# A change to a kernel

A Trainium2 kernel in raw Bass. Each change is traced through the code before it is run; then its result is given, and at the end why.

## The inputs

From the reference program:

~~~python
D_MODEL = 1024
BATCH = 1
SEQ = 1024
DEPTH = 1
DEC_BATCH = 8
DEC_SEQ = 4
PAST_LEN = 4096
PAGE_SIZE = 128
MIX_ATTN = D_MODEL // 2
N_HEADS = 8
HEAD_DIM = MIX_ATTN // N_HEADS
N_KV_HEADS = 2
GROUP = N_HEADS // N_KV_HEADS
CONV_CH = D_MODEL - MIX_ATTN
CONV_W = 31
CMP_BLOCK = 32
CMP_STRIDE = 16
CMP_HID = 2 * HEAD_DIM
SLC_BLOCK = 64
TOP_K = 16
WINDOW = 512
Q_BLOCK = 128
D_FF = 4 * D_MODEL
PLE_DIM = 256
Q_COLS = N_HEADS * HEAD_DIM
KV_COLS = 2 * N_KV_HEADS * HEAD_DIM
GATE_COLS = 3 * N_HEADS
CONV_COLS = 2 * CONV_CH
N_IN = Q_COLS + 3 * KV_COLS + GATE_COLS + CONV_COLS
EPS = 1e-6
NEG = -1e30
FORCE_BONUS = 1e4
kernel_name = "nsa_conformer_parallel_heads_step"
F32 = jnp.float32
~~~

The reference program's inputs, by name, type and shape:

~~~text
x_prompt: float32 [1, 1024, 1024]
x_sample: float32 [8, 4, 1024]
p_prompt: float32 [1, 1, 1024, 256]
p_sample: float32 [1, 8, 4, 256]
cache_cmp_kv: float32 [1, 320, 128, 2, 2, 64]
cache_slc_kv: float32 [1, 320, 128, 2, 2, 64]
cache_win_kv: float32 [1, 8, 512, 2, 2, 64]
state_conv: float32 [1, 8, 30, 512]
page_table: int32 [8, 32]
g_attn: float32 [1, 1024]
w_in: float32 [1, 1024, 2328]
w_cmp1: float32 [1, 2, 32, 64, 128]
w_cmp2: float32 [1, 2, 128, 64]
pe_cmp: float32 [1, 2, 32, 64]
conv_w: float32 [1, 31, 512]
conv_b: float32 [1, 512]
ln_conv_g: float32 [1, 512]
ln_conv_b: float32 [1, 512]
w_out: float32 [1, 1024, 1024]
g_mlp: float32 [1, 1024]
w_up: float32 [1, 1024, 4096]
w_down: float32 [1, 4096, 1024]
g_ple: float32 [1, 1024]
w_ple: float32 [1, 256, 1024]
w_ple_gate: float32 [1, 1024, 1024]
g_final: float32 [1024]
~~~

## The kernel

This version passes the check below. Parts that the changes do not touch are left out, as marked.

~~~python
from contextlib import ExitStack
import concourse.bass as bass
from concourse import mybir
ALU = mybir.AluOpType
ACT = mybir.ActivationFunctionType
AX_X = mybir.AxisListType.X
F32 = mybir.dt.float32
F32R = mybir.dt.float32r
I32 = mybir.dt.int32
ds = bass.ds
P = 128
D = 1024
KT = D // P
T = 1024
QB = T // P
B, NEW = 8, 4
SR = B * NEW
R = T + SR
NCH = 3
CH = R // NCH
PAST, PAGE = 4096, 128
NPG = PAST // PAGE
N_POOL = 320
H, KVH, G, DH = 8, 2, 4, 64
# ... lines 25 to 37 left out
EPS = 1e-6
# ... lines 39 to 44 left out
def after(eng, sem, n):
    if n > 0:
        eng.wait_ge(sem, n)
# ... lines 48 to 52 left out
    def at(self, name, shape, dtype, offset):
        return self.nc.alloc_sbuf_tensor_at(name, shape, dtype, offset=self.base + offset)
    def sem(self, name):
        s = self.nc.alloc_semaphore(name=name)
        self.sems.append(s)
        return s
# ... lines 59 to 70 left out
SMALL_OFF = VCS_OFF + 8 * K1
AREA = 58 * K1
def build_program(nc, a):
    with ExitStack() as ctx:
        c = Chip(nc, ctx)
        c.a = a
        small = [SMALL_OFF]
        def keep(name, shape, dtype=F32):
            n = 4
            for s in shape[1:]:
                n *= s
            off = small[0]
            small[0] += -(-n // 32) * 32
            assert small[0] <= AREA
# ... lines 85 to 91 stand in the diff
        c.slope = keep("slope", [P, H])
        c.qscale = keep("qscale", [P, PAIRS])
        c.neg_slope = keep("neg_slope", [P, H])
# ... lines 95 to 104 stand in the diff
        c.VcS = c.at("VcS", [P, 2, B, P], F32, VCS_OFF)
        front(c)
        c.clear_semaphores(c.stored)
        rest(c)
        return c
class Weights:
    def __init__(self, c, name, off, raw_slots=1, nk=KT, split_off=None):
        self.c, self.nk, self.raw_slots = c, nk, raw_slots
        self.raw = [c.at(f"{name}_raw{s}", [P, nk, P], F32, off + 512 * nk * s) for s in range(raw_slots)]
# ... lines 114 to 122 left out
    def load(self, sp, t, s, parts):
        rs = s % self.raw_slots
        after(sp, self.lo_ready, t - self.raw_slots + 1)
        for index, src in parts:
            sp.dma_start(self.raw[rs][index], src).then_inc(self.loaded[rs], 16)
    def split_hi(self, act, t, s, n_parts, nk=None):
# ... lines 129 to 133 left out
        self.c.nc.scalar.activation(self.hi[s][:, 0:nk, :], self.raw[rs][:, 0:nk, :], ACT.Copy).then_inc(self.hi_ready, 1)
# ... lines 135 to 139 left out
    def multiply(self, pe, t, s, ps, xhi, xlo, nk=None, before=None, between=None):
# ... lines 141 to 157 left out
def three(ap):
    return ap.rearrange("p (j n) -> p j n", n=CH)
# ... lines 160 to 173 left out
NR = QB + 1
# ... lines 175 to 202 left out
def front(c):
# ... lines 204 to 245 left out
    raw = [c.at(f"raw{s}", [P, 4, 8 * DH], F32, raw_at[s]) for s in range(4)]
# ... lines 247 to 266 left out
    c.S = [c.at(f"S{i}", [P, KVH, width_of(i)], F32, S_OFF + 2 * S_PLACE[i]) for i in range(2)]
# ... lines 268 to 295 left out
    zeroed, qb_ready, gate_kept, g_moved = c.sem("sampled_zeroed"), c.sem("qb_ready"), c.sem("gate_kept"), c.sem("gates_moved")
    alo_read, q_out, c.q_back = c.sem("a_lo_read"), c.sem("q_spilled"), c.sem("q_back")
    w1_late, w1_loaded, w1_hi, w1_lo, w2_loaded = c.sem("w1_late_loaded"), [c.sem("w1_loaded0"), c.sem("w1_loaded1")], c.sem("w1_hi"), c.sem("w1_lo"), c.sem("w2_loaded")
    raw_loaded = [[c.sem(f"raw_loaded_{queue}{s}") for s in range(4)] for queue in ("sp", "pool")]
# ... lines 300 to 309 left out
    with (nc.psum_tensor("ps_a", [P, 512], F32) as ps_a, nc.psum_tensor("ps_b", [P, 512], F32) as ps_b,
          nc.psum_tensor("ps_p1", [P, NCH, 512], F32) as ps1, nc.psum_tensor("ps_p0", [P, NCH, 512], F32) as ps0, nc.Block() as block):
        ps = (ps0, ps1)
        small = (ps_a, ps_b)
# ... lines 314 to 320 left out
        def load_quad(eng, engine_type, part, g):
# ... lines 322 to 333 left out
            if g == 0:
                pages = [cp_pages[n:n + 1] for n in range(4 * part, 4 * part + 4)]
            else:
# ... lines 337 to 339 left out
                pages = [cs_pages[ds(page, 1)] for page in at]
            for n, page in enumerate(pages):
                half, i = n % 2, 2 * part + n // 2
                eng.dma_start(raw[s][DH * half:DH * half + DH, i, :], page.rearrange("o q f -> (o q) f")).then_inc(raw_loaded[0 if g < 2 else part][s], 16)
        @block.sync
        def _(sp):
# ... lines 346 to 414 left out
            for e in range(3):
                sp.dma_start(c.gate_s[:, :, e], g_dram[e].rearrange("g p -> p g"), allow_slow_non_contiguous=True).then_inc(g_moved, 16)
            for g in range(7, 1 + NQD * B):
                load_quad(sp, mybir.EngineType.SP, 0, g)
            sp.wait_ge(relaid_ready, NQD * B)
# ... lines 420 to 424 left out
        def _(pool):
            nc.gpsimd.memset(c.ident[:], 0.0).then_inc(made, 1)
            nc.gpsimd.memset(c.ones[:], 1.0).then_inc(made, 1)
            nc.gpsimd.memset(c.eps[:], EPS).then_inc(made, 1)
# ... lines 429 to 440 left out
            nc.gpsimd.memset(c.QB[:], 0.0).then_inc(zeroed, 1)
# ... lines 442 to 448 left out
            pool.dma_start(c.pages[0:1, :], a["page_table"].rearrange("(o b) n -> o (b n)", o=1)).then_inc(pages_loaded, 16)
# ... lines 450 to 520 left out
        def _(act):
# ... lines 522 to 532 left out
            def high(r):
                n = n_rows(r)
                for half in range(2):
                    act.wait_ge(turned[half], aux(f"xn{r}") + 1)
                    nc.scalar.activation(Ahi[:, 4 * half:4 * half + 4, P * r:P * r + n], small[half][:, 0:4 * n].rearrange("p (k n) -> p k n", n=n),
                                         ACT.Copy).then_inc(x_hi, 1)
# ... lines 539 to 585 left out
            def silu(n, k):
                if n in SILU_UNITS and k % 2 == 1:
                    act.wait_ge(ln_scaled, NCH)
                    t = 2 * SILU_UNITS.index(n) + k // 2
                    nc.scalar.activation(c.y[:, t, :], c.y[:, t, :], ACT.Silu, bias=c.conv_v[:, 2, t:t + 1],
                                         scale=c.conv_v[:, 1, t:t + 1]).then_inc(ln_done, 1)
# ... lines 592 to 608 left out
            def rooted(r):
# ... lines 610 to 681 left out
            def gelu(n):
# ... lines 683 to 691 left out
                nc.scalar.activation(hid[:, n % 2, 0:w], ps_h[n % 2][:, 0:w], ACT.Gelu_apprx_tanh,
                                     bias=c.pe_bias[:, cc:cc + 1]).then_inc(gelu_done, 1)
# ... lines 694 to 958 left out
        def _(dve):
# ... lines 960 to 981 left out
            def scale(r):
# ... lines 983 to 1100 left out
            def keep(n):
                b, ch = UNITS[n]
                dve.wait_ge(l2_done, n + 1)
                head = slice(DH * (ch % 2), DH * (ch % 2) + DH)
                if b is None:
                    if ch == 0:
                        V_.tensor_copy(c.KcP[:], ps_o[n % 2][:, 0:64]).then_inc(l2_kept, 1)
                    else:
                        V_.tensor_copy(c.VcP[0:64, :], ps_o[n % 2][0:64, 0:P]).then_inc(l2_kept, 1)
                elif ch < 2:
                    V_.tensor_copy(c.KcS[head, b, :], ps_o[n % 2][head, 0:NC]).then_inc(l2_kept, 1)
                else:
                    V_.tensor_copy(c.VcS[:, :, b, head], ps_o[n % 2][:, 0:2 * DH].rearrange("p (f d) -> p f d", d=DH)).then_inc(l2_kept, 1)
            def norm(n):
                j, step = divmod(n - FIRST_NORM, 3)
                if 0 <= j < NCH:
                    part = slice(CH * j, CH * j + CH)
                    def added(x, at):
# ... lines 1119 to 1152 left out
            def value_weights_low(half):
                dve.wait_ge(w1_hi, 2 + half)
                js = slice(8 * half, 8 * half + 8)
                raw = (w1early[:], w1raw[1][:, js, :])[half]
# ... lines 1157 to 1257 left out
class NextNorm:
    def __init__(self, c, name, gain, x_ready, sq, before=0):
        self.c, self.gain, self.sq = c, gain, sq
        self.x_ready, self.before = x_ready, before
# ... lines 1262 to 1264 left out
        self.added = c.sem(f"{name}_sq_added")
    def act(self, act, j, s):
# ... lines 1267 to 1270 left out
        nc.scalar.activation(c.Ahi2[:, ds(j, 1), :].rearrange("p o r -> p (o r)"), x, ACT.Copy,
                             scale=c.gains[:, self.gain, ds(j, 1)]).then_inc(self.hi, 1)
# ... lines 1273 to 1290 left out
        self.summed, self.stat = c.sem(f"{name}_summed"), c.sem(f"{name}_stat")
# ... lines 1292 to 1345 left out
S_OFF = AREA + 76032
PT_OFF = S_OFF + 38400
RAW_OFF = AREA + 143616
# ... lines 1349 to 1355 left out
RAW_PLACE = (AREA + 8192, RAW_OFF, HIY_OFF, HIY_OFF + 8192, AREA)
def attend(c, ps):
    nc, a = c.nc, c.a
    S = c.S + [c.at(f"S{i}", [P, KVH, width_of(i)], F32, S_OFF + 2 * S_PLACE[i]) for i in range(2, QB)]
# ... lines 1360 to 1364 left out
    raw = [c.at(f"s_raw{s}", [P, 8, 256], F32, RAW_PLACE[s]) for s in range(5)]
# ... lines 1366 to 1403 left out
        at = branch_columns(i)
        return [(1, k, at[1][0] + P * k) for k in range(i + 1)] + [(2, k, at[2][0] + P * (k - w0)) for k in range(w0, i + 1)] + [(0, 0, 0)]
    BLOCKS = [blocks_of(i) for g, i in UNITS]
# ... lines 1407 to 1423 left out
        return next((z for z in range(NZ) if START[z] + after_start == st), None)
    def weighed_at(st):
        return next((z for z in range(NZ) if START[z] + (4 if place(z) == 0 else 3) == st), None)
    def chosen_at(st, after_start):
        return next((gr for gr in range(2) if CHOOSE[gr] + after_start == st), None)
    def joined_at(st, after_start):
        return next((gr for gr in range(2) if START[NQ + (NQ + 1) * gr] + after_start == st), None)
# ... lines 1431 to 1490 left out
    def on_sp(sp):
        for h in range(2 * NZ):
# ... lines 1493 to 1495 left out
            for bb in (2 * (h % 2), 2 * (h % 2) + 1):
# ... lines 1497 to 1499 left out
                else:
                    _, pages = nc.values_load_multi_w_load_instructions(
# ... lines 1502 to 1504 left out
    def on_pool(pool):
# ... lines 1506 to 1513 left out
        def bias(z):
# ... lines 1515 to 1539 left out
    def on_pe(pe):
        def bank(t):
# ... lines 1542 to 1565 left out
        def turn(k):
            n, b0 = groups[k]
            blocks = BLOCKS[n][b0:b0 + 2]
# ... lines 1569 to 1686 left out
    def on_act(act):
# ... lines 1688 to 1699 left out
        def bank(t):
            act.wait_ge(t_done, turn_no[t] + 1)
            return ps_T[:, turn_no[t] % 3, :]
        def keep(k):
            w = 2 * P * len(BLOCKS[groups[k][0]][groups[k][1]:groups[k][1] + 2])
            nc.scalar.activation(PTs[k % 4][:, 0:w], bank(("p", k))[:, 0:w], ACT.Copy).then_inc(kept[0], 1)
        def keep_keys(z, bb):
            nc.scalar.activation(KT_[bb][:], bank(("k", z, bb)), ACT.Copy).then_inc(kept[0], 1)
        def keep_weights(z):
            nc.scalar.activation(PTq[:].rearrange("p j r -> p (j r)"), bank(("q", z)), ACT.Copy).then_inc(kept[0], 1)
            if place(z) < 2:
                w = P * (3 if place(z) == 0 else 1)
                nc.scalar.activation(PTn[:].rearrange("p j r -> p (j r)")[:, 0:w], bank(("n", z))[:, 0:w], ACT.Copy).then_inc(kept[0], 1)
        def keep_o(n):
            g, i = UNITS[n]
            act.wait_ge(pv_done, n + 1)
            nc.scalar.activation(c.mixA[:, g, P * i:P * i + P], ps_O[:, 0:P], ACT.Copy).then_inc(o_kept, 1)
        def quad_exps(z):
# ... lines 1718 to 1720 left out
            if place(z) < 2:
                e = 1 - place(z)
                x = Snew[:, e, 0:SR]
                nc.scalar.activation(x, x, ACT.Exp, bias=shift, scale=slope, accum_out=part_sum[:, z % 2, 1:2]).then_inc(sx_done, 1)
            else:
                nc.scalar.activation(alpha[:, z % 2:z % 2 + 1], mx[:, place(z) - 1:place(z)], ACT.Exp, bias=shift, scale=slope).then_inc(sx_done, 1)
            nc.scalar.activation(Ss[z % 2][:], Ss[z % 2][:], ACT.Exp, bias=shift, scale=slope, accum_out=part_sum[:, z % 2, 0:1]).then_inc(sx_done, 1)
        late = []
        for n in range(NU):
            for j, share in enumerate(with_step(n)):
# ... lines 1731 to 1749 left out
                if gr is not None:
                    act.wait_ge(cmp_ready, gr + 1)
                    nc.scalar.activation(Pc[:], Pc[:], ACT.Exp, bias=nm[:, 2:3], scale=c.row_slope[:, 0:1], accum_out=csum[:, 0:1]).then_inc(cmp_exp, 1)
# ... lines 1753 to 1756 left out
                if k is not None:
                    if k == 0:
                        act.wait_ge(t_done, turn_no["o", NZ - 2] + 1)
                    nc.scalar.activation(c.y_hi[:, k, :], c.y[:, k, :], ACT.Copy).then_inc(c.mix_hi, 1)
# ... lines 1761 to 1764 left out
        for g in range(PAIRS):
# ... lines 1766 to 1768 left out
            nc.scalar.activation(c.mix_hi_part[:, g, :], c.mixA[:, g, :], ACT.Copy).then_inc(c.mix_hi, 1)
    def on_dve(dve):
        V_ = nc.vector
# ... lines 1772 to 1776 left out
        def bank(t):
# ... lines 1778 to 1808 left out
        def keep(k):
            w = 2 * P * len(BLOCKS[groups[k][0]][groups[k][1]:groups[k][1] + 2])
            V_.tensor_copy(PTs[k % 4][:, 0:w], bank(("p", k))[:, 0:w]).then_inc(kept[1], 1)
        def keep_keys(z, bb):
            V_.tensor_copy(KT_[bb][:], bank(("k", z, bb))).then_inc(kept[1], 1)
# ... lines 1814 to 1828 left out
        def choose(gr):
            V_.tensor_tensor(score[:, 0:64], bank(("i", gr))[:, 0:64], bonus[:, 0:64], ALU.add).then_inc(kept[1], 1)
# ... lines 1831 to 1936 left out
HID_OFF = AREA
# ... lines 1938 to 1951 left out
    with nc.psum_tensor("ps", [P, 8, 512], F32) as ps, nc.Block() as block:
# ... lines 1953 to 1972 left out
                on_dve(dve)
HALF = R // 2
HC = HALF // 2
# ... lines 1976 to 1982 stand in the diff
        def blocks(name, off, width):
            n = 4 * KH * width
            return (c.at(f"{name}_hi", [P, KH, width], F32R, off), c.at(f"{name}_lo", [P, KH, width], F32R, off + n),
                    c.at(f"{name}_sum", [P, KH, width], F32, off + n))
        self.a11 = blocks("a11", S_OFF, HALF)
# ... lines 1988 to 1994 stand in the diff
        self.s3_sum, self.s3_hi, self.s3_lo = c.sem("s3_sum"), c.sem("s3_hi"), c.sem("s3_lo")
        self.s1_part, self.s1_sum, self.s1_hi, self.s1_lo = c.sem("s1_part"), c.sem("s1_sum"), c.sem("s1_hi"), c.sem("s1_lo")
        self.s2_sum, self.s2_hi, self.s2_lo = c.sem("s2_sum"), c.sem("s2_hi"), c.sem("s2_lo")
        self.s4_sum, self.s4_hi, self.s4_lo = c.sem("s4_sum"), c.sem("s4_hi"), c.sem("s4_lo")
    def g(self, j):
        return self.c.gains[:, self.gain, j:j + 1]
    def x(self, j, half):
        return self.c.xT[:, j, HALF * half:HALF * half + HALF]
    def act(self, act, j):
        nc, m = self.c.nc, j // 2
        act.wait_ge(self.x_ready, j + 1)
        if j % 2:
            nc.scalar.activation(self.a2[0][:, m, :], self.c.xT[:, j, :], ACT.Copy, scale=self.g(j)).then_inc(self.hi, 1)
        else:
            nc.scalar.activation(self.a11[0][:, m, :], self.x(j, 0), ACT.Copy, scale=self.g(j)).then_inc(self.hi, 1)
        after(act, self.added, j - 1)
        nc.scalar.activation(self.sq[j % 2][:], self.c.xT[:, j, :], ACT.Square).then_inc(self.sq_ready, 1)
        if j % 2 == 0:
            act.wait_ge(self.s3_sum, m + 1)
            nc.scalar.activation(self.s3[0][:, m, :], self.s3[2][:, m, :], ACT.Copy, scale=self.g(j)).then_inc(self.s3_hi, 1)
    def dve(self, dve, j):
        V_, m = self.c.nc.vector, j // 2
# ... lines 2017 to 2024 left out
        V_.scalar_tensor_tensor(out=self.a11[1][:, m, :], in0=self.x(j, 0), scalar=self.g(j), in1=self.a11[0][:, m, :].bitcast(F32),
                                op0=ALU.mult, op1=ALU.subtract).then_inc(self.lo, 1)
        dve.wait_ge(self.s3_hi, m + 1)
        V_.scalar_tensor_tensor(out=self.s3[1][:, m, :], in0=self.s3[2][:, m, :], scalar=self.g(j), in1=self.s3[0][:, m, :].bitcast(F32),
                                op0=ALU.mult, op1=ALU.subtract).then_inc(self.s3_lo, 1)
    def pool(self, pool, j):
        c, nc = self.c, self.c.nc
        pool.wait_ge(self.sq_ready, j + 1)
        if j == 0:
            nc.gpsimd.tensor_tensor(c.rstd[:], self.sq[0][:], c.eps[:].to_broadcast([P, R]), ALU.add).then_inc(self.added, 1)
        else:
            pool.wait_ge(self.added, j)
            nc.gpsimd.tensor_tensor(c.rstd[:], c.rstd[:], self.sq[j % 2][:], ALU.add).then_inc(self.added, 1)
def out_projection(c, ps):
# ... lines 2039 to 2042 left out
    sq = [c.at(f"sq_o{s}", [P, R], F32, AREA + 33792 + 4224 * s) for s in range(2)]
    W = c.W_out
    N = HalfOperands(c, 1, W.free, sq)
    c.N_out = N
# ... lines 2047 to 2053 stand in the diff
        for t in range(KT):
            n = slice(t * P, t * P + P)
            W.load(sp, t, t % 2, [((slice(0, DH), slice(0, PAIRS)), heads[0, :, :, n]), ((slice(DH, P), slice(0, PAIRS)), heads[1, :, :, n]),
                                  ((slice(0, P), slice(PAIRS, KT)), conv[:, :, n])])
            if t == 1:
                sp.wait_ge(c.mix_lo, CT)
                sp.dma_start(c.xT[:, 0:CT, :].rearrange("p k r -> p (k r)"), c.x_spill[:, 0:CT * R]).then_inc(x_back, 16)
                sp.wait_ge(c.pv_done, c.n_units)
                sp.wait_ge(c.bank_kept[1], c.sampled_kept)
# ... lines 2063 to 2069 stand in the diff
            W.split_lo(pool, t, t % 2)
            N.pool(pool, t - 2)
        N.pool(pool, KT - 2)
# ... lines 2073 to 2077 left out
    def on_pe(pe):
        for t in range(KT):
# ... lines 2080 to 2087 left out
            for n, k in enumerate(K_ORDER):
                if t == 0:
                    pe.wait_ge(c.mix_lo, n + 1)
                for m, (w, x) in enumerate(((W.hi, hi), (W.hi, lo), (W.lo, hi))):
                    for j in range(NCH):
                        mm = nc.tensor.matmul(banks[t % 2][:, j, 0:CH], w[t % 2][:, k, :], x(k)[:, CH * j:CH * j + CH],
                                              start=(n == 0 and m == 0), stop=(n == KT - 1 and m == 2))
                if t == KT - 1 and n == CT - 1:
                    mm.then_inc(c.y_used, 1)
            mm.then_inc(W.done, 1)
    def add_rows(dve, t):
        dve.wait_ge(W.done, t + 1)
        nc.vector.tensor_tensor(three(c.xT[:, t, :]), banks[t % 2][:, :, 0:CH], three(c.xT[:, t, :]), ALU.add).then_inc(W.free, 1)
    def on_dve(dve):
        dve.wait_ge(x_back, 32)
        for t in range(KT - 1):
            add_rows(dve, t)
# ... lines 2105 to 2111 stand in the diff
NS_UP = len(PRODUCTS)
def hidden_up(c, ps):
# ... lines 2114 to 2126 stand in the diff
    t3, t2_part, t2, t4, t1 = c.sem("t3_made"), c.sem("t2_part"), c.sem("t2_made"), c.sem("t4_made"), c.sem("t1_made")
    p1_kept, p7_kept = c.sem("p1_kept"), c.sem("p7_kept")
    u2, u3, u4 = c.sem("u2_made"), c.sem("u3_made"), c.sem("u4_made")
# ... lines 2130 to 2141 stand in the diff
    def raw_there(eng, n):
        eng.wait_ge(raw_loaded[n % 2], 16 * (n // 2 + 1))
    def on_sp(sp):
        def pair(n):
# ... lines 2146 to 2149 left out
            else:
                sp.wait_ge(lo_ready, AT[n - 2, "p3"] + 1)
            sp.dma_start(raw[n % 2][:], up[:, :, 2 * P * n:2 * P * n + 2 * P]).then_inc(raw_loaded[n % 2], 16)
        def store(n, half):
# ... lines 2154 to 2157 left out
            sp.dma_start(c.h_dram[2 * n + half], (cs1, cs2)[half][:]).then_inc(h_stored[half], 16)
# ... lines 2159 to 2167 left out
        c.store_hidden = store
    def on_pool(pool):
# ... lines 2170 to 2175 left out
        def third(n):
            pool.wait_ge(p7_kept, n + 1)
            pool.wait_ge(u2, n + 1)
            after(pool, h_stored[0], 16 * n)
            nc.gpsimd.tensor_tensor(cs1[:, HALF:R], tmp2[:], tmp7[:], ALU.add).then_inc(u3, 1)
        def lower_right(n):
            pool.wait_ge(c12, n + 1)
            nc.gpsimd.tensor_tensor(cs2[:, HALF:R], cs2[:, HALF:R], tmp7[:], ALU.add).then_inc(c22, 1)
        for s in range(3):
            low(s)
        N.pool(pool, KT - 1)
# ... lines 2187 to 2193 stand in the diff
                lower_right(n)
        third(NP - 1)
        c.lower_right = lower_right
    def on_act(act):
        def high(s):
            n, kind = PRODUCTS[s]
            if s >= 4:
                act.wait_ge(done, s - 3)
            elif s < 2:
                act.wait_ge(before.done, KT - 1)
            else:
                act.wait_ge(before.done, KT)
            if kind in ("p1", "p2", "p3"):
                raw_there(act, n)
                src = block(n, int(kind != "p1"), int(kind == "p3"))
            elif kind == "p6":
                act.wait_ge(t2, n + 1)
                src = t2_neg[:]
            else:
                act.wait_ge({"p7": t3, "p4": t4, "p5": t1}[kind], n + 1)
                src = w_sum[s % 4][:]
# ... lines 2215 to 2222 stand in the diff
            nc.scalar.activation(two(tmp7[:]), region(n, "p7"), ACT.Copy).then_inc(p7_kept, 1)
        def square(n, half):
            act.wait_ge((r1, r2)[half], n + 1)
            x = (cs1, cs2)[half]
            nc.scalar.activation(x[:], x[:], ACT.Square).then_inc((h1, h2)[half], 1)
        def s1_part(m):
            nc.scalar.activation(N.s1[2][:, m, :], N.x(2 * m, 1), ACT.Copy, scale=N.g(2 * m)).then_inc(N.s1_part, 1)
        def operand_high(ops, made, ready, m):
            act.wait_ge(made, m + 1)
            nc.scalar.activation(ops[0][:, m, :], ops[2][:, m, :], ACT.Copy).then_inc(ready, 1)
# ... lines 2233 to 2267 stand in the diff
            n, kind = PRODUCTS[s - 4]
            if kind == "p1":
                keep_p1(n)
            elif kind == "p7":
                keep_p7(n)
            high(s)
            if kind == "p5" and n:
                square(n, 0)
            elif kind == "p2" and n >= 2:
                square(n - 1, 1)
        c.keep_p7, c.square_hidden = keep_p7, square
# ... lines 2279 to 2285 stand in the diff
                if first is not None:
                    first(k)
                for m in range(2):
                    for j in range(2):
                        nc.tensor.matmul(ps[:, bank + j, 0:HC], w_hi[s % 4][:, k, :], ops[m][:, k, c0 + HC * j:c0 + HC * j + HC],
                                         start=(k == 0 and m == 0), stop=False)
            pe.wait_ge(lo_ready, s + 1)
            for k in range(KH):
                for j in range(2):
                    mm = nc.tensor.matmul(ps[:, bank + j, 0:HC], w_lo[s % 4][:, k, :], ops[0][:, k, c0 + HC * j:c0 + HC * j + HC],
                                          start=False, stop=(k == KH - 1))
            mm.then_inc(done, 1)
        def mean_squares():
            pe.wait_ge(N.added, KT)
            pe.wait_ge(p7_kept, 1)
            pe.wait_ge(c11, 1)
            for j in range(NCH):
                mm = nc.tensor.matmul(ps[:, 2 + j, 0:CH], c.ones[:], c.rstd[:, CH * j:CH * j + CH], start=True, stop=True)
            mm.then_inc(summed, 1)
# ... lines 2305 to 2307 left out
        pe.wait_ge(N.s3_lo, KH)
        product(1)
        pe.wait_ge(before.free, KT)
        product(2, lambda k: pe.wait_ge(N.lo, 2 * k + 2))
        pe.wait_ge(c.o_kept, c.n_units)
# ... lines 2313 to 2321 stand in the diff
    def on_dve(dve):
        V_ = nc.vector
        def slot(n, kind):
            s = AT[n, kind]
# ... lines 2326 to 2332 left out
        def make_t3(n):
            raw_there(dve, n)
            V_.tensor_tensor(slot(n, "p7"), block(n, 1, 1), block(n, 0, 1), ALU.subtract).then_inc(t3, 1)
        def make_t2(n):
            raw_there(dve, n)
            if n:
                dve.wait_ge(lo_ready, AT[n - 1, "p6"] + 1)
# ... lines 2340 to 2342 left out
        def make_t4(n):
            dve.wait_ge(t2, n + 1)
            V_.tensor_tensor(slot(n, "p4"), block(n, 1, 0), t2_neg[:], ALU.add).then_inc(t4, 1)
        def make_t1(n):
            V_.tensor_tensor(slot(n, "p5"), block(n, 0, 1), block(n, 0, 0), ALU.subtract).then_inc(t1, 1)
        def upper_left(n):
# ... lines 2349 to 2360 stand in the diff
            after(dve, h_stored[1], 16 * n)
            V_.tensor_tensor(two(cs2[:, HALF:R]), region(n, "p5"), two(tmp2[:]), ALU.add).then_inc(u4, 1)
        def lower_left(n):
            dve.wait_ge(done, AT[n, "p4"] + 1)
            dve.wait_ge(u3, n + 1)
            V_.tensor_tensor(two(cs1[:, HALF:R]), region(n, "p4"), two(cs1[:, HALF:R]), ALU.add).then_inc(c21, 1)
        def upper_right(n):
            dve.wait_ge(done, AT[n, "p3"] + 1)
            dve.wait_ge(u4, n + 1)
            V_.tensor_tensor(two(cs2[:, 0:HALF]), region(n, "p3"), two(cs2[:, HALF:R]), ALU.add).then_inc(c12, 1)
        def rectify(n, half):
            if half == 0:
                dve.wait_ge(c11, n + 1)
# ... lines 2374 to 2378 left out
            V_.scalar_tensor_tensor(out=x, in0=x, scalar=0.0, in1=c.rstd[:] if n else x, op0=ALU.max, op1=ALU.mult).then_inc((r1, r2)[half], 1)
        def s1_sum(m):
            dve.wait_ge(N.s1_part, m + 1)
            x = N.s1[2][:, m, :]
            V_.scalar_tensor_tensor(out=x, in0=N.x(2 * m + 1, 1), scalar=N.g(2 * m + 1), in1=x, op0=ALU.mult, op1=ALU.add).then_inc(N.s1_sum, 1)
        def s2_sum(m):
            dve.wait_ge(N.s1_sum, m + 1)
            V_.scalar_tensor_tensor(out=N.s2[2][:, m, :], in0=N.x(2 * m, 0), scalar=N.g(2 * m), in1=N.s1[2][:, m, :],
                                    op0=ALU.mult, op1=ALU.subtract).then_inc(N.s2_sum, 1)
        def s4_sum(m):
            dve.wait_ge(N.s2_sum, m + 1)
            V_.scalar_tensor_tensor(out=N.s4[2][:, m, :], in0=N.x(2 * m + 1, 0), scalar=N.g(2 * m + 1), in1=N.s2[2][:, m, :],
                                    op0=ALU.mult, op1=ALU.add).then_inc(N.s4_sum, 1)
# ... lines 2392 to 2432 stand in the diff
        upper_right(0)
        make_t4(1)
        make_t1(1)
# ... lines 2436 to 2441 left out
        dve.wait_ge(inverse, NCH)
# ... lines 2443 to 2446 left out
        for n in range(2, NP):
# ... lines 2448 to 2451 left out
            make_t1(n)
            rectify(n - 1, 1)
            second(n)
            if n + 1 < NP:
# ... lines 2456 to 2459 left out
        c.last_pair = lower_left, rectify, fourth, upper_right
    c.up_done, c.up_lo, c.h_stored, c.consumed = done, lo_ready, h_stored, consumed
    return on_sp, on_pool, on_act, on_pe, on_dve
# ... lines 2463 to 2469 stand in the diff
def hidden_down(c, ps):
    nc, a = c.nc, c.a
    NF = FF // P
    Hhi = [c.at(f"Hhi{i}", [P, R], F32R, F_PLACE[i]) for i in range(NF)]
    Hlo = [c.at(f"Hlo{i}", [P, R], F32R, F_PLACE[i] + 4224) for i in range(NF)]
    Hraw = [c.at(f"Hraw{i}", [P, R], F32, F_PLACE[i] + 4224) for i in range(NF)]
    sq = [c.at(f"sq{s}", [P, R], F32, HID_OFF + 67584 + 4224 * s) for s in range(2)]
    down = a["w_down"].rearrange("o (k p) n -> p (o k) n", p=P)
    W = Weights(c, "wd", RAW_OFF, 2, KT, KCS_OFF)
    N = NextNorm(c, "m", 2, W.free, sq, N_DOWN - KT)
# ... lines 2480 to 2490 left out
    h_part, h_scaled, h_hi, h_lo = c.sem("h_part"), c.sem("h_scaled"), c.sem("h_hi"), c.sem("h_lo")
# ... lines 2492 to 2495 left out
    def on_sp(sp):
        def weights(t):
# ... lines 2498 to 2500 left out
            for i, f in enumerate(F_ORDER[F_FIRST[g]:F_FIRST[g] + GROUPS[g]]):
# ... lines 2502 to 2505 left out
            for i, f, n in runs:
                sp.dma_start(W.raw[t % 2][:, i:i + n, :], down[:, f:f + n, P * j:P * j + P]).then_inc(W.loaded[t % 2], 16)
        def hidden(i):
            f = F_ORDER[i]
            sp.wait_ge(c.h_stored[f % 2], 16 * (f // 2 + 1))
# ... lines 2511 to 2517 stand in the diff
            elif i < 24:
                sp.wait_ge(W.done, KT)
# ... lines 2520 to 2522 left out
        sp.wait_ge(c.up_lo, AT[NP - 2, "p3"] + 1)
        weights(0)
        weights(1)
        c.store_hidden(NP - 2, 0)
        hidden(0)
        hidden(1)
        c.store_hidden(NP - 2, 1)
        for i in range(2, 8):
            hidden(i)
# ... lines 2532 to 2541 stand in the diff
                sp.wait_ge(W.done, N_DOWN - KT)
                sp.dma_start(p_rows[:], a["p_prompt"].rearrange("o b (r p) f -> p (o b r) f", p=P)).then_inc(p_loaded, 16)
# ... lines 2544 to 2562 left out
    def on_act(act):
        def weights_high(t):
            nk = GROUPS[tiles[t][0]]
            act.wait_ge(W.loaded[t % 2], loaded_by(t))
            if t < 2:
                act.wait_ge(c.up_done, AT[NP - 1, ("p4", "p3")[t]] + 1)
            after(act, W.done, t - 1)
            nc.scalar.activation(W.hi[t % 2][:, 0:nk, :], W.raw[t % 2][:, 0:nk, :], ACT.Copy).then_inc(W.hi_ready, 1)
        def hidden_high(i):
# ... lines 2572 to 2574 left out
            nc.scalar.activation(Hhi[i][:], Hraw[i][:], ACT.Copy).then_inc(h_hi, 1)
        hidden_high(0)
        hidden_high(1)
        c.keep_p7(NP - 1)
        hidden_high(2)
        weights_high(0)
        hidden_high(3)
        c.square_hidden(NP - 1, 0)
# ... lines 2583 to 2592 stand in the diff
                N.act(act, t - 2 - (N_DOWN - KT), t % 2)
        for s in range(2):
            N.act(act, KT - 2 + s, s)
            lead.act(act, s)
    def on_pe(pe):
        def turn_p(q):
            if q == 0:
                pe.wait_ge(p_loaded, 32)
            after(pe, c.p_kept, q - 1)
# ... lines 2602 to 2607 left out
        for t, (g, j) in enumerate(tiles):
            if t == 0:
                pe.wait_ge(c.consumed["p7"], NP)
                pe.wait_ge(c.consumed["p4"], NP)
            elif t == 1:
                pe.wait_ge(c.consumed["p5"], NP)
                pe.wait_ge(c.consumed["p3"], NP)
# ... lines 2615 to 2623 left out
    def on_dve(dve):
        V_ = nc.vector
# ... lines 2626 to 2629 left out
        def scale_hidden(i):
            n = UNSCALED.index(i)
            dve.wait_ge(h_loaded[i % 8], 16 * (i // 8 + 1))
            V_.tensor_tensor(Hraw[i][:], Hraw[i][:], c.rstd[:], ALU.mult).then_inc(h_part, 1)
            dve.wait_ge(h_part, n + 1)
            V_.tensor_tensor(Hraw[i][:], Hraw[i][:], c.rstd[:], ALU.mult).then_inc(h_scaled, 1)
# ... lines 2636 to 2653 left out
        for t, (g, j) in enumerate(tiles):
# ... lines 2655 to 2663 left out
            V_.tensor_tensor(x, banks[t % 2][:, :, 0:CH], x, ALU.add).then_inc(W.free, 1)
# ... lines 2665 to 2674 left out
def embedding(c, ps):
# ... lines 2676 to 2681 left out
    rstd = c.at("rstd_ple", [P, R], F32, HID_OFF + 58880)
# ... lines 2683 to 2685 left out
    W, before, ssq, sq = c.W_ple, c.W_mlp, c.rstd, c.sq
# ... lines 2687 to 2698 left out
    TURN_BANKS, SUM_BANK = (1, 5, 3), 2
    LATE_BANKS = {6: 0, 7: 4, 8: 6}
# ... lines 2701 to 2734 left out
    def on_pool(pool):
        def add(n):
# ... lines 2737 to 2740 left out
            if n in (0, KT):
                if n == 0:
                    pool.wait_ge(rms.stat, NCH)
                nc.gpsimd.tensor_tensor(x, s, c.eps[:].to_broadcast([P, width(n)]), ALU.add).then_inc(ssq_added, 1)
# ... lines 2745 to 2755 left out
    def on_act(act):
        def high(t):
            last = max(n for n in range(NUSE) if USES[n][2] == t - 2)
            act.wait_ge(W.loaded[t % 2], 16 * (t // 2 + 1))
            act.wait_ge(g_done, last + 1)
            nc.scalar.activation(W.hi[t % 2][:], W.raw[t % 2][:], ACT.Copy).then_inc(W.hi_ready, 1)
# ... lines 2762 to 2765 left out
        def next_norm(n):
# ... lines 2767 to 2774 left out
            nc.scalar.activation(x, x, ACT.Copy, scale=c.gains[:, 3, r:r + 1]).then_inc(x_scaled, 1)
        def roots(part):
            for r0, r1, n in ((0, 6, P),) if part == 0 else ((6, QB, P), (QB, NR, SR)):
                act.wait_ge(stat, 1 if part == 0 else 5)
                nc.scalar.activation(rs[0:n, r0:r1], rs[0:n, r0:r1], ACT.Sqrt).then_inc(stat, 1)
        def row(r):
# ... lines 2781 to 2785 left out
            nc.scalar.activation(rows[r % 4][0:n, 0:512], ps[0:n, TURN_BANKS[2 * r % 3] if r < 6 else LATE_BANKS[r], :], ACT.Copy, scale=rs[0:n, r:r + 1]).then_inc(kept_a, 1)
        act.wait_ge(c.p_kept, 5)
        nc.scalar.activation(Phi[:], c.pT[:], ACT.Copy).then_inc(p_hi, 1)
        act.wait_ge(c.ple_loaded, 16)
        act.wait_ge(before.done, c.n_down)
        nc.scalar.activation(plw_hi[:], c.ple_raw[:], ACT.Copy).then_inc(plw_split, 1)
# ... lines 2792 to 2809 left out
    def on_pe(pe):
# ... lines 2811 to 2882 left out
        def turn_late(r, k):
            bank = LATE_BANKS[r] if k < 4 else TURN_BANKS[r - 6]
# ... lines 2885 to 2902 left out
    def on_dve(dve):
        V_ = nc.vector
        def gated(n):
            dve.wait_ge(g_done, n + 1)
            after(dve, x_added, n - 1)
            V_.tensor_tensor(cut(n, sg[n % 2][:, 0:width(n)]), pieces(n, gate_banks(n)), cut(n, rstd[:, columns(n)]), ALU.mult).then_inc(g_read, 1)
# ... lines 2909 to 2916 left out
        def stats(part):
            dve.wait_ge(stat_done, part + 1)
            blocks = ((0, 6, P),) if part == 0 else ((6, QB, P), (QB, NR, SR))
            for r0, r1, n in blocks:
                V_.tensor_scalar(rs[0:n, r0:r1], ps[0:n, SUM_BANK, r0:r1], 1.0 / D, EPS, ALU.mult, ALU.add).then_inc(stat, 1)
# ... lines 2922 to 2934 left out
        for n in range(NUSE):
            if n >= KT + 1 and n - 1 < KT + 6:
                t = n - 1
                dve.wait_ge(W.hi_ready, t + 1)
                V_.tensor_tensor(W.lo[t % 2][:], W.raw[t % 2][:], W.hi[t % 2][:].bitcast(F32), ALU.subtract).then_inc(W.lo_ready, 1)
# ... lines 2940 to 2976 left out
~~~

## The check

Each version is built for the chip and then run in the instruction-level simulator with its race detector on. The run must end, and the outputs must be finite and agree with the reference within bounds. A version can fail by a data race, a semaphore race, a deadlock, NaN or inf, wrong values, a read of memory that it has not written, or a refusal by the build. The simulator fills memory that was never written with NaN and refuses most reads of bytes that still belong to an earlier tile.

## Change 1, to the kernel above

~~~diff
--- before.py
+++ after.py
@@ -85,7 +85,6 @@
             return c.at(name, shape, dtype, off)
         c.ident = keep("ident", [P, P])
         c.ones = keep("ones", [P, P])
-        c.pages = keep("pages", [1, B * NPG], I32)
         c.gains = keep("gains", [P, 4, KT])
         c.conv_w = keep("conv_w", [P, CT, CW])
         c.conv_v = keep("conv_v", [P, 3, CT])
@@ -95,10 +94,13 @@
         c.neg_row_slope = keep("neg_row_slope", [P, 1])
         c.row_slope = keep("row_slope", [P, 1])
         c.pe_bias = keep("pe_bias", [P, 2])
+        c.gate_s = keep("gate_s", [P, 2, 3])
+        c.eps = keep("eps", [P, 1])
+        c.eps_col = keep("eps_col", [P, 1])
+        c.dead_off = small[0]
+        c.pages = keep("pages", [1, B * NPG], I32)
         c.gate_p = keep("gate_p", [P, QB, 3 * H])
-        c.gate_s = keep("gate_s", [P, 2, 3])
         c.QB = keep("QB", [P, B, 32])
-        c.eps = keep("eps", [P, 1])
         c.xT = c.at("xT", [P, KT, R], F32, XT_OFF)
         c.rstd = c.at("rstd", [P, R], F32, RSTD_OFF)
         c.KcS = c.at("KcS", [P, B, 256], F32, KCS_OFF)
@@ -1976,7 +1978,8 @@
 KH = KT // 2
 NP = FF // P // 2
 A2_OFF = S_OFF + 33792
-Z_OFF = AREA + 50688
+Z_OFF = AREA + 16896
+S2_OFF = AREA + 59136
 class HalfOperands:
     def __init__(self, c, gain, x_ready, sq):
         self.c, self.gain, self.sq, self.x_ready = c, gain, sq, x_ready
@@ -1988,7 +1991,7 @@
         self.s3 = blocks("s3", S_OFF + 16896, HALF)
         self.a2 = blocks("a2", A2_OFF, R)
         self.s1 = blocks("s1", AREA, HALF)
-        self.s2 = blocks("s2", AREA + 16896, HALF)
+        self.s2 = blocks("s2", S2_OFF, HALF)
         self.s4 = blocks("s4", AREA + 33792, HALF)
         self.hi, self.lo = c.sem("op_hi_ready"), c.sem("op_lo_ready")
         self.sq_ready, self.added = c.sem("op_sq_ready"), c.sem("op_sq_added")
@@ -2047,7 +2050,7 @@
     c.y_used = c.sem("y_used")
     heads = a["w_out"][0, 0:H * DH, :].rearrange("(e i d) n -> e d i n", e=KVH, d=DH)
     conv = a["w_out"][0, H * DH:, :].rearrange("(k p) n -> p k n", p=P)
-    zeroed = c.sem("zeroed")
+    zeroed = c.zeroed = c.sem("zeroed")
     banks = (ps[:, 0:3, :], ps[:, 4:7, :])
     def on_sp(sp):
         sp.wait_ge(c.t_done, c.slot_free)
@@ -2063,7 +2066,8 @@
                 sp.dma_start(c.xT[:, CT:KT, :].rearrange("p k r -> p (k r)"), c.x_spill[:, CT * R:KT * R]).then_inc(x_back, 16)
     def on_pool(pool):
         nc.gpsimd.memset(c.eps[:], 0.0).then_inc(zeroed, 1)
-        pool.wait_ge(zeroed, 1)
+        nc.gpsimd.memset(c.eps_col[:], EPS).then_inc(zeroed, 1)
+        pool.wait_ge(zeroed, 2)
         W.split_lo(pool, 0, 0)
         W.split_lo(pool, 1, 1)
         for t in range(2, KT):
@@ -2105,7 +2109,8 @@
             N.dve(dve, t)
     c.add_out_rows = add_rows
     return on_sp, on_pool, on_act, on_pe, on_dve
-FIRST_PRODUCTS = [(0, "p1"), (0, "p7"), (0, "p2"), (0, "p4"), (0, "p5"), (0, "p6"), (1, "p1"), (0, "p3")]
+FIRST_PRODUCTS = [(0, "p1"), (0, "p7"), (0, "p2"), (0, "p4"), (1, "p1"), (0, "p5"), (0, "p6"), (0, "p3")]
+FIRST_BANKS = (0, 1, 2, 3, 0, 1, 2, 0, 1, 3, 2)
 KINDS = ("p1", "p2", "p6", "p7", "p4", "p5", "p3")
 PRODUCTS = FIRST_PRODUCTS + [(n, kind) for n in range(1, NP) for kind in KINDS if (n, kind) != (1, "p1")]
 AT = {p: s for s, p in enumerate(PRODUCTS)}
@@ -2114,13 +2119,14 @@
     nc, a = c.nc, c.a
     N, before = c.N_out, c.W_out
     up = a["w_up"].rearrange("o (k p) n -> p (o k) n", p=P)
-    raw = [c.at(f"up_raw{s}", [P, KT, 2 * P], F32, (RAW_OFF, Z_OFF + 16832)[s]) for s in range(2)]
+    raw = [c.at(f"up_raw{s}", [P, KT, 2 * P], F32, (RAW_OFF, AREA + 50688)[s]) for s in range(2)]
     w_hi = [c.at(f"up_hi{s}", [P, KH, P], F32R, KCS_OFF + 2048 * s) for s in range(4)]
     w_lo = [c.at(f"up_lo{s}", [P, KH, P], F32R, KCS_OFF + 8192 + 2048 * s) for s in range(4)]
     w_sum = [c.at(f"up_sum{s}", [P, KH, P], F32, KCS_OFF + 8192 + 2048 * s) for s in range(4)]
     cs1, cs2 = c.at("cs1", [P, R], F32, Z_OFF), c.at("cs2", [P, R], F32, Z_OFF + 4224)
     t2_neg = c.at("t2_neg", [P, KH, P], F32, Z_OFF + 8448)
-    tmp1, tmp2, tmp7 = [c.at(f"tmp{n}", [P, HALF], F32, Z_OFF + 10496 + 2112 * i) for i, n in enumerate((1, 2, 7))]
+    tmp1 = [c.at(f"tmp1_{s}", [P, HALF], F32, (Z_OFF + 10496, c.dead_off)[s]) for s in range(2)]
+    tmp2, tmp7 = [c.at(f"tmp{n}", [P, HALF], F32, Z_OFF + 12608 + 2112 * i) for i, n in enumerate((2, 7))]
     c.h_dram = nc.dram_tensor("hidden", [FF // P, P, R], F32, kind="Internal").ap()
     raw_loaded = [c.sem(f"up_raw_loaded{s}") for s in range(2)]
     hi_ready, lo_ready, done = c.sem("up_hi_ready"), c.sem("up_lo_ready"), c.sem("up_done")
@@ -2130,12 +2136,16 @@
     c11, c21, c12, c22 = c.sem("c11_made"), c.sem("c21_made"), c.sem("c12_made"), c.sem("c22_made")
     r1, r2, h1, h2 = c.sem("r1_made"), c.sem("r2_made"), c.sem("h1_made"), c.sem("h2_made")
     h_stored = [c.sem("h1_stored"), c.sem("h2_stored")]
-    summed, mean_ready, rooted, inverse = c.sem("n1_summed"), c.sem("n1_mean"), c.sem("n1_root"), c.sem("n1_inverse")
+    summed, rooted, inverse = c.sem("n1_summed"), c.sem("n1_root"), c.sem("n1_inverse")
     consumed = {"p1": p1_kept, "p2": c11, "p6": u2, "p7": p7_kept, "p4": c21, "p5": u4, "p3": c12}
     def block(n, row, col):
         return raw[n % 2][:].rearrange("p (k e) f -> p k e f", e=2)[:, :, row, P * col:P * col + P]
+    def bank_of(s):
+        return 2 * (FIRST_BANKS[s] if s < len(FIRST_BANKS) else s % 4)
+    def product_before(s):
+        return next(x for x in range(s - 1, -1, -1) if bank_of(x) == bank_of(s))
     def region(n, kind):
-        bank = 2 * (AT[n, kind] % 4)
+        bank = bank_of(AT[n, kind])
         return ps[:, bank:bank + 2, 0:HC]
     def two(ap):
         return ap.rearrange("p (j n) -> p j n", n=HC)
@@ -2187,7 +2197,9 @@
         low(3)
         for s in range(4, NS_UP):
             n, kind = PRODUCTS[s - 4]
-            if kind == ("p7" if n else "p6"):
+            if s == AT[0, "p6"] + 3:
+                third(0)
+            elif kind == "p7" and n:
                 third(n)
             low(s)
             if kind == "p3":
@@ -2215,8 +2227,9 @@
             nc.scalar.activation(w_hi[s % 4][:], src, ACT.Copy).then_inc(hi_ready, 1)
         def keep_p1(n):
             act.wait_ge(done, AT[n, "p1"] + 1)
-            after(act, u2, n)
-            nc.scalar.activation(two(tmp1[:]), region(n, "p1"), ACT.Copy).then_inc(p1_kept, 1)
+            after(act, u2, n - 1)
+            after(act, c11, n - 1)
+            nc.scalar.activation(two(tmp1[n % 2][:]), region(n, "p1"), ACT.Copy).then_inc(p1_kept, 1)
         def keep_p7(n):
             act.wait_ge(done, AT[n, "p7"] + 1)
             after(act, c22, n)
@@ -2233,35 +2246,35 @@
         s1_high = lambda m: operand_high(N.s1, N.s1_sum, N.s1_hi, m)
         s2_high = lambda m: operand_high(N.s2, N.s2_sum, N.s2_hi, m)
         s4_high = lambda m: operand_high(N.s4, N.s4_sum, N.s4_hi, m)
+        high(0)
+        high(1)
         act.wait_ge(c.y_used, 1)
         for m in range(3):
             s1_part(m)
-        high(0)
         for m in range(3):
             s1_high(m)
-        high(1)
+        for m in range(3):
+            s2_high(m)
         high(2)
         N.act(act, KT - 1)
         s1_part(3)
         high(3)
         keep_p1(0)
+        s1_high(3)
+        s2_high(3)
+        keep_p7(0)
         high(4)
-        s2_high(0)
-        keep_p7(0)
-        s2_high(1)
-        s2_high(2)
-        s1_high(3)
+        act.wait_ge(N.added, KT)
+        for m in range(KH):
+            s4_high(m)
         high(5)
-        s2_high(3)
         high(6)
-        s4_high(0)
+        act.wait_ge(summed, 1)
+        act.wait_ge(c.zeroed, 2)
+        nc.scalar.activation(three(c.rstd[:]), ps[:, 2:2 + NCH, 0:CH], ACT.Sqrt, bias=c.eps_col[:, 0:1], scale=1.0 / D).then_inc(rooted, 1)
         high(7)
-        for m in range(1, KH):
-            s4_high(m)
+        keep_p1(1)
         high(8)
-        act.wait_ge(mean_ready, 1)
-        nc.scalar.activation(c.rstd[:], c.rstd[:], ACT.Sqrt).then_inc(rooted, 1)
-        keep_p1(1)
         high(9)
         high(10)
         for s in range(11, NS_UP):
@@ -2279,7 +2292,7 @@
     def on_pe(pe):
         def product(s, first=None):
             n, kind = PRODUCTS[s]
-            bank = 2 * (s % 4)
+            bank = bank_of(s)
             ops, c0 = {"p1": (N.a11, 0), "p2": (N.a2, 0), "p4": (N.a2, HALF), "p7": (N.s3, 0), "p5": (N.s1, 0), "p6": (N.s2, 0), "p3": (N.s4, 0)}[kind]
             pe.wait_ge(hi_ready, s + 1)
             for k in range(KH):
@@ -2313,9 +2326,9 @@
         product(3)
         mean_squares()
         for s in range(4, NS_UP):
-            n, kind = PRODUCTS[s - 4]
+            n, kind = PRODUCTS[product_before(s)]
             if s == 5:
-                pe.wait_ge(mean_ready, 1)
+                pe.wait_ge(rooted, 1)
             pe.wait_ge(consumed[kind], n + 1)
             made = {(0, "p5"): N.s1_lo, (0, "p6"): N.s2_lo, (0, "p3"): N.s4_lo}.get(PRODUCTS[s])
             product(s, made and (lambda k: pe.wait_ge(made, k + 1)))
@@ -2349,12 +2362,12 @@
             dve.wait_ge(done, AT[n, "p2"] + 1)
             dve.wait_ge(p1_kept, n + 1)
             after(dve, h_stored[0], 16 * n)
-            V_.tensor_tensor(two(cs1[:, 0:HALF]), region(n, "p2"), two(tmp1[:]), ALU.add).then_inc(c11, 1)
+            V_.tensor_tensor(two(cs1[:, 0:HALF]), region(n, "p2"), two(tmp1[n % 2][:]), ALU.add).then_inc(c11, 1)
         def second(n):
             dve.wait_ge(done, AT[n, "p6"] + 1)
             dve.wait_ge(p1_kept, n + 1)
             after(dve, u3, n)
-            V_.tensor_tensor(two(tmp2[:]), region(n, "p6"), two(tmp1[:]), ALU.add).then_inc(u2, 1)
+            V_.tensor_tensor(two(tmp2[:]), region(n, "p6"), two(tmp1[n % 2][:]), ALU.add).then_inc(u2, 1)
         def fourth(n):
             dve.wait_ge(done, AT[n, "p5"] + 1)
             dve.wait_ge(u2, n + 1)
@@ -2392,41 +2405,35 @@
         def operand_low(ops, high, ready, m):
             dve.wait_ge(high, m + 1)
             V_.tensor_tensor(ops[1][:, m, :], ops[2][:, m, :], ops[0][:, m, :].bitcast(F32), ALU.subtract).then_inc(ready, 1)
-        def mean_square():
-            dve.wait_ge(summed, 1)
-            V_.tensor_scalar(three(c.rstd[:]), ps[:, 2:2 + NCH, 0:CH], 1.0 / D, EPS, ALU.mult, ALU.add).then_inc(mean_ready, 1)
         def invert(j):
             dve.wait_ge(rooted, 1)
             x = c.rstd[:, CH * j:CH * j + CH]
             V_.reciprocal(x, x).then_inc(inverse, 1)
-        dve.wait_ge(c.y_used, 1)
+        make_t3(0)
         for m in range(3):
             s1_sum(m)
-        make_t3(0)
+        for m in range(3):
+            s2_sum(m)
+        for m in range(3):
+            operand_low(N.s1, N.s1_hi, N.s1_lo, m)
+        c.add_out_rows(dve, KT - 1)
         make_t2(0)
-        c.add_out_rows(dve, KT - 1)
         make_t4(0)
-        s2_sum(0)
-        s2_sum(1)
         N.dve(dve, KT - 1)
-        make_t1(0)
-        s2_sum(2)
         s1_sum(3)
         s2_sum(3)
-        for m in range(KH):
-            operand_low(N.s1, N.s1_hi, N.s1_lo, m)
+        operand_low(N.s1, N.s1_hi, N.s1_lo, 3)
         upper_left(0)
-        mean_square()
         for m in range(KH):
             s4_sum(m)
+        make_t1(0)
+        for m in range(KH):
             operand_low(N.s2, N.s2_hi, N.s2_lo, m)
+        for m in range(KH):
+            operand_low(N.s4, N.s4_hi, N.s4_lo, m)
         second(0)
-        operand_low(N.s4, N.s4_hi, N.s4_lo, 0)
-        operand_low(N.s4, N.s4_hi, N.s4_lo, 1)
         lower_left(0)
         fourth(0)
-        operand_low(N.s4, N.s4_hi, N.s4_lo, 2)
-        operand_low(N.s4, N.s4_hi, N.s4_lo, 3)
         make_t2(1)
         make_t3(1)
         rectify(0, 0)
@@ -2463,7 +2470,7 @@
 GROUPS = (8, 8, 8, 4, 4)
 F_FIRST = (0, 8, 16, 24, 28)
 F_ORDER = tuple(range(2, 10)) + (0, 1) + tuple(range(10, FF // P))
-F_PLACE = ([S_OFF + 8448 * i for i in range(8)] + [AREA + 8448 * i for i in range(8)] + [S_OFF + 8448 * i for i in range(8)]
+F_PLACE = ([S_OFF + 8448 * i for i in range(8)] + [AREA + 8448 * i for i in (0, 1, 4, 5, 6, 7, 2, 3)] + [S_OFF + 8448 * i for i in range(8)]
            + [AREA + 8448 * i for i in (0, 1, 5, 6, 2, 3, 4, 7)])
 UNSCALED = (F_ORDER.index(0), F_ORDER.index(1))
 N_DOWN = len(GROUPS) * KT
@@ -2511,7 +2518,7 @@
             if i < 8:
                 sp.wait_ge(c.up_done, AT[NP - 1, "p1" if i < 2 else "p7" if i < 4 else "p4"] + 1)
             elif i < 16:
-                sp.wait_ge(c.up_done, AT[NP - 1, "p5" if i < 10 else "p6" if i < 12 else "p3"] + 1)
+                sp.wait_ge(c.up_done, AT[NP - 1, "p5" if i < 10 else "p3"] + 1)
                 if i >= 14:
                     for half in range(2):
                         sp.wait_ge(c.h_stored[half], 16 * NP)
@@ -2532,10 +2539,11 @@
         weights(2)
         c.store_hidden(NP - 1, 0)
         weights(3)
-        c.store_hidden(NP - 1, 1)
         for t, (g, j) in enumerate(tiles):
             if t >= 4:
                 weights(t)
+            if t == 4:
+                c.store_hidden(NP - 1, 1)
             if ahead(g, j) is not None:
                 hidden(ahead(g, j))
             if t == N_DOWN - KT + 2:
@@ -2583,10 +2591,11 @@
         for i in range(4, 8):
             hidden_high(i)
         weights_high(1)
-        c.square_hidden(NP - 1, 1)
         for t, (g, j) in enumerate(tiles):
             if t >= 2:
                 weights_high(t)
+            if t == 3:
+                c.square_hidden(NP - 1, 1)
             if ahead(g, j) is not None:
                 hidden_high(ahead(g, j))
             if t - 2 >= N_DOWN - KT:
~~~

### Trace

1. Hunks in order.
- Small tensors: `c.pages` moves; `gate_s` and `eps` move up; `eps_col` is new; `c.dead_off` is the offset where pages, gate_p and QB start.
- `Z_OFF` goes to AREA+16896; s2 goes to `S2_OFF` = AREA+59136.
- Out projection: `c.zeroed` is exported, with a second memset and a wait for 2.
- `FIRST_PRODUCTS` is reordered; `FIRST_BANKS` is added.
- up_raw1 goes to AREA+50688; tmp1 becomes two slots.
- `mean_ready` is removed; `bank_of` and `product_before` are added.
- Pool: `third(0)` at s=9. ACT: `keep_p1` waits change, the lead-in order changes, and Sqrt now reads PSUM.
- PE: bank, consumer and `rooted` waits. DVE: lead-in order, `mean_square` and the `y_used` wait removed.
- Down: `F_PLACE`, the wait for i<16, the last store at t=4, the last square at t=3.

2. Small space. Visible rows: ident 512, ones 512, pages 1024, gains 128, conv_w 512, conv_v 64, six of 32, gate_p 768, gate_s 32, QB 1024, eps 32, which is 4800; eps_col makes 4832. `VCS_OFF`, on which SMALL_OFF rests, is not printed. xT 33792, rstd 4224, KcS 8192 and VcS 8192 sum to 54400, and if packed from 0 they leave 59392-54400 = 4992. Growth is 32 bytes. The dead area is 1024+768+1024 = 2816, and tmp1_1 takes 2112, so it stays clear of `eps`, `eps_col` and `gate_s`, which sit below.

3. Is the dead area really dead? Its first write is `keep_p1(1)`, which waits for done≥5. Product 4 follows `mean_squares`, whose `pe.wait_ge(c11, 1)` needs DVE's `upper_left(0)`, queued after all of DVE's attention work. Pages are read for attention's page loads, before out projection can finish. Nothing printed reads these tensors later.

4. Area layout, bytes from AREA: s1 0-16896; Z: cs1 16896, cs2 21120, t2_neg 25344, tmp1_0 27392, tmp2 29504, tmp7 31616-33728; s4 33792-50688; raw1 50688-58880; s2 59136-76032, and S_OFF starts at 76032. No two overlap. sq_o (33792-42240) lies under s4's hi half. ACT's new `act.wait_ge(N.added, KT)` precedes every `s4_high`, and Pool's eighth add means both sq slots were read. s4's sum half starts at 42240, clear of sq.

5. Old tenants. Z is first written by `make_t2(0)`, after `add_out_rows(KT-1)` and so after `W.done` 8, or by `keep_p1(0)` after up product 0, which follows out projection on PE. That is safe for whatever PE read there. s2 is riskier: `s2_sum(0..2)` and `s2_high(0..2)` run when only `y_used` is known, through `s1_part` → `s1_sum` → `s2_sum`. If AREA+59136 held the attention half's operands, PE's last tile would still be reading them. HIY_OFF and the mix offsets are left out. The old s2 waited for `add_out_rows(KT-1)`, and the new one goes exactly 16896 (one y operand) below S_OFF, which fits y_hi living there. Open, not shown.

6. raw1 similarly moves to 50688-58880, loaded by `pair(1)`, whose wait is in left-out lines. Old Z at that place was first written only after `W.done` 8. Whether the left-out wait covers the new bytes cannot be told.

7. Does removing DVE's `y_used` wait expose `make_t3(0)`? It writes up_sum1 at KCS_OFF+10240. DVE has already passed `add_rows(KT-2)`, which waits for `W.done` 7, the same value `high(0)` and `high(1)` require for slots 0 and 1.

8. Banks. Products: 0 p1, 1 p7, 2 p2, 3 p4, 4 p1(1), 5 p5, 6 p6, 7 p3, 8 p2(1), 9 p6(1), 10 p7(1), 11 p4(1), 12 p5(1), 13 p3(1), 14 p1(2). Bank pairs: 0,1,2,3,0,1,2,0,1,3,2,3,0,1,2. Predecessors: 4→0, 5→1, 6→2, 7→4 (p1_kept≥2), 8→5 (u4), 9→3 (c21), 10→6 (u2), 11→9 (u2≥2), 12→7 (c12), 13→8 (c11≥2), 14→10, 15→11. Each is the true last user. A middle trip, s=18, gives 14, the s-4 rule again.

9. `mean_squares` writes banks 2, 3 and 4 after `p7_kept` 1 and `c11` 1. Sqrt reads them. Product 5 (banks 2,3) waits for `rooted`, and product 6 (4,5) comes behind it on PE. Product 4 uses 0,1 only. ACT writes `rstd` after `summed`, so PE's read is finished; `invert` waits for `rooted`.

10. Sqrt operands: scale 1/D and bias `eps_col[:, 0:1]`, a [P,1] pointer. The Trainium skill states ACTIVATE as func(scale*in+bias) with such pointers, and ScalarE may read PSUM. `eps_col` is written by Pool; `c.zeroed` reaching 2 needs both memsets, and ACT waits for 2.

11. Deadlock, lead-in. `high(1)` needs t3: DVE's first item. `s1_high(0..2)`, then `s2_high(0..2)`, need sums that DVE issues with no later ACT input. DVE's `operand_low` s1 follows `s1_hi`. `high(2)` needs `W.done` 8. `N.act(7)` needs `add_out_rows(7)`, which DVE reaches. `high(3)` needs t4, before `N.dve(7)` on DVE. `keep_p7(0)` needs product 1; `s2_high(3)` needs `s2_sum(3)`, before `upper_left(0)`. `N.added` 8: Pool does low(0..2), then the eighth add, before low(3). `s4_high` needs `upper_left(0)`, hence product 2, whose high(2) and low(2) are earlier. `high(5)` needs `make_t1(0)`, which follows only `s4_sum`. The wait for `summed` has p7_kept, c11 and added all met earlier. No cycle.

12. Second stretch. `second(0)` needs product 6; `third(0)` sits before low(9), after low(8), which needs `high(8)`, behind `keep_p1(1)` (done≥5). `lower_left(0)` needs u3 from that. Product 7 needs p1_kept 2, issued after `high(7)`. Product 8 needs `fourth(0)`. Product 11 needs `second(1)`; its exact place on DVE is left out, but it depends on product 9 only.

13. tmp1 reuse: `keep_p1(n)` waits for u2 and c11 ≥ n-1, the two readers of pair n-2, the same slot. Correct for n=2: both ≥1.

14. DVE in-place order, for the values: `s4_sum` reads s2's sum for every m before `operand_low(N.s2)` overwrites it, and `s2_sum` reads s1's sum before `operand_low(N.s1)`. The reads that follow writes carry waits (`s1_sum`, `s2_sum`).

15. Down. i=8,9 lie in s1 (p5); i=10-13 cover 33792-67584, that is s4, raw1 and part of s2, all behind p3, the last product; i=14,15 cover Z, behind p3 and both `h_stored` at 16*NP. `store_hidden(NP-1, 1)` now goes out at t=4. If `ahead` gives 8+j, `hidden(14)` is at t=6, after the store. The square at t=3 follows `weights_high(3)`, which needs W.done 2; tile 1 needs u4 and c12, neither of which needs that square.

16. Weighing. No fault follows from the printed lines. The riskiest accesses are s2's early writes and the raw1 load; s2's chain is closed by `act.wait_ge(c.y_used, 1)` if y lives there, and raw1 rests on an unseen wait. If either is wrong, a data race would be first. The forecast is a pass.

Verdict before the run: it passes the check (chance of passing: 71 in 100).

### Result

The version passed the check. It also gave the right result on a Trainium2 chip.

## Why change 1 passed

A near version failed with a data race:

~~~text
PsumBankConflict: PSUM bank conflict (core 0): DVE READ(ps) and the earlier PE WRITE(ps) both use PSUM bank 0, partitions 0-31, and nothing orders them: the earlier instruction is PE instruction #9348 and engine DVE is only synchronized with PE instructions through #9311.
Prior Instruction I-24262 :  PE Matmult wait:S[h_lo]>=7 out=[dt.float32@ps_set:[[4096, 128], [1, 352]]] in=[dt.float32r@Hhi6_10700_set:[[1056, 128], [1, 352]], dt.float32r@wd_hi0_10794_set+768:[[1024, 128], [1, 128]]] start_tensor_calc=False stop_tensor_calc=False tile_size=(128, 128) tile_position=(0, 0) 
[cut]
~~~

From that version to this one:

~~~diff
--- before.py
+++ after.py
@@ -2111,5 +2111,5 @@
     return on_sp, on_pool, on_act, on_pe, on_dve
 FIRST_PRODUCTS = [(0, "p1"), (0, "p7"), (0, "p2"), (0, "p4"), (1, "p1"), (0, "p5"), (0, "p6"), (0, "p3")]
-FIRST_BANKS = (0, 1, 2, 3, 0, 1, 2)
+FIRST_BANKS = (0, 1, 2, 3, 0, 1, 2, 0, 1, 3, 2)
 KINDS = ("p1", "p2", "p6", "p7", "p4", "p5", "p3")
 PRODUCTS = FIRST_PRODUCTS + [(n, kind) for n in range(1, NP) for kind in KINDS if (n, kind) != (1, "p1")]
@@ -2142,5 +2142,5 @@
         return raw[n % 2][:].rearrange("p (k e) f -> p k e f", e=2)[:, :, row, P * col:P * col + P]
     def bank_of(s):
-        return 2 * (FIRST_BANKS[s] if s < 7 else (s - 7) % 4)
+        return 2 * (FIRST_BANKS[s] if s < len(FIRST_BANKS) else s % 4)
     def product_before(s):
         return next(x for x in range(s - 1, -1, -1) if bank_of(x) == bank_of(s))
~~~

Down projection inherits the banks of the last four up products, and its printed waits assume which they are. NP is 16, so there are 112 products; the last four, 108 to 111, are p7, p4, p5, p3. `s % 4` puts them at banks 0, 2, 4, 6, two banks each. Tile 0 waits for `consumed["p7"]` and `consumed["p4"]`, the readers of banks 0 to 3; tile 1 waits for p5 and p3, banks 4 to 7.

The near version's `(s - 7) % 4` puts the same products at 2, 4, 6, 0. Then p3 sits in banks 0 and 1, and tile 0 does not wait for `c12`. The message fits: the PE matmul multiplies `Hhi6` by `wd_hi0` at +768 (k = 6) into bank 0, which is down tile 0. The DVE read is not named; likely it is `upper_right(NP - 1)`, the DVE reader of p3.

`FIRST_BANKS` with eleven entries bridges the reordered start, so that `s % 4` holds from s = 11 and the end meets the old waits. `product_before` cannot cover this, since it orders up products only. The rule is in the message: an engine's access to a PSUM bank and 32-partition quadrant must be ordered with another engine's access to the same bank and quadrant. The Trainium skill says such collisions raise an error on trn2; the near version on a chip is not run. This version was right on a chip.

The trace in hindsight. The forecast was right, but the place that the near version broke was not examined. Step 8 came nearest: its banks for products 0 to 14 and its predecessors for products 4 to 15 recount correctly, yet it stopped at s = 18 and did not run 108 to 111. Step 15 quoted the tile 1 needs, "u4 and c12", without matching them to banks, so the handover to down tile 0 was left open; the result closes it. Step 12 is too strong in one clause: `second(1)` does not depend on product 9 only, since its printed lines also wait for `p1_kept` 2 and `u3` 1; both come from work queued earlier (`keep_p1(1)`, `third(0)`), so no deadlock follows. Steps 5 and 6 rested on left-out lines (the old tenant of s2's bytes, the wait in `pair(1)`), and step 15 on a guess about `ahead`. The passing run met no race in these, though it does not show which line orders them.

To carry over. When a change renumbers the PSUM banks of a product sequence, compute the banks of the last products too, and match them to the waits by which the next phase takes over those banks.
